# A change to a kernel

A Trainium2 kernel in Tile. Each change is traced through the code before it is run; then its result is given, and at the end why.

## The inputs

From the reference program:

~~~python
D_MODEL = 1024
BATCH = 1
SEQ = 256
DEPTH = 2
DIFF_QK_DIM = 64
DIFF_V_DIM = 2 * DIFF_QK_DIM
N_DIFF_HEADS = (D_MODEL // 2) // DIFF_V_DIM
DIFF_WIDTH = N_DIFF_HEADS * DIFF_V_DIM
SG_GROUP_DIM = 128
N_SG_GROUPS = (D_MODEL // 2) // SG_GROUP_DIM
SG_WIDTH = N_SG_GROUPS * SG_GROUP_DIM
MIX_WIDTH = DIFF_WIDTH + SG_WIDTH
CHUNK = 128
QK_COLS = N_DIFF_HEADS * 2 * DIFF_QK_DIM
IN_COLS = 2 * QK_COLS + DIFF_WIDTH + 2 * SG_WIDTH
ROPE_THETA = 10000.0
Q_BLOCK = 128
N_EXPERT_GROUPS = 4
EXPERTS_PER_GROUP = 8
N_EXPERTS = N_EXPERT_GROUPS * EXPERTS_PER_GROUP
TOP_K_IN_GROUP = 2
D_EXPERT = 512
DEEPNORM_ALPHA = (2.0 * DEPTH) ** 0.25
DEEPNORM_BETA = (8.0 * DEPTH) ** -0.25
LN_EPS = 1e-5
ADA_SCALE = 0.1
kernel_name = "hymba_diffattn_sgmlp_hmoe_deepnorm"
~~~

The reference program's inputs, by name, type and shape:

~~~text
x: float32 [1, 256, 1024]
c: float32 [1, 1024]
w_ada: float32 [2, 1024, 6144]
b_ada: float32 [2, 6144]
w_in: float32 [2, 1024, 2560]
lambda_q1: float32 [2, 64]
lambda_k1: float32 [2, 64]
lambda_q2: float32 [2, 64]
lambda_k2: float32 [2, 64]
subln_g: float32 [2, 128]
sg_ln_g: float32 [2, 4, 128]
sg_ln_b: float32 [2, 4, 128]
w_spatial: float32 [2, 4, 128, 128]
b_spatial: float32 [2, 4, 128]
w_out: float32 [2, 1024, 1024]
ln1_g: float32 [2, 1024]
ln1_b: float32 [2, 1024]
w_group: float32 [2, 1024, 4]
b_group: float32 [2, 4]
w_router: float32 [2, 4, 1024, 8]
b_router: float32 [2, 4, 8]
w_gate: float32 [2, 32, 1024, 512]
w_up: float32 [2, 32, 1024, 512]
w_down: float32 [2, 32, 512, 1024]
ln2_g: float32 [2, 1024]
ln2_b: float32 [2, 1024]
~~~

## The kernel

This version passes the check below. Parts that the changes do not touch are left out, as marked.

~~~python
import math
from contextlib import ExitStack
import concourse.bass as bass
import concourse.tile as tile
from concourse import mybir
from concourse._compat import with_exitstack
F32 = mybir.dt.float32
BF16 = mybir.dt.bfloat16
I32 = mybir.dt.int32
AF = mybir.ActivationFunctionType
ALU = mybir.AluOpType
AX = mybir.AxisListType
PSUM = bass.MemoryType.PSUM
P = 128
SLOTS = 64
RING = 17
UNCOND = 4
EPS = 1e-5
LNEXP = "natural_log_exp_and_others"
OFF = 1024.0
@with_exitstack
def kernel_body(
    ctx: ExitStack,
    tc: tile.TileContext,
    x, c, w_ada, b_ada, w_in, lambda_q1, lambda_k1, lambda_q2, lambda_k2, subln_g,
    sg_ln_g, sg_ln_b, w_spatial, b_spatial, w_out, ln1_g, ln1_b, w_group, b_group,
    w_router, b_router, w_gate, w_up, w_down, ln2_g, ln2_b, rope_cos, rope_sin,
    out,
):
    nc = tc.nc
    V, S, G, T = nc.vector, nc.scalar, nc.gpsimd, nc.tensor
    L = w_in.shape[0]
    D = x.shape[2]
    NT = x.shape[1]
    NTC = NT // P
    KD = D // P
    DE = w_gate.shape[3]
    KF = DE // P
    NE = w_gate.shape[1]
    NG = w_group.shape[2]
    EG = NE // NG
    NQ = NE // 4
    H = 4
    ALPHA = (2.0 * L) ** 0.25
    HALF = D // 2
    ctx.enter_context(tc.manual_schedule())
    ring = ctx.enter_context(tc.tile_pool(name="ring", bufs=1))
    const = ctx.enter_context(tc.tile_pool(name="const", bufs=1))
    small = ctx.enter_context(tc.tile_pool(name="small", bufs=2))
    rows = ctx.enter_context(tc.tile_pool(name="rows", bufs=1))
    pa = ctx.enter_context(tc.tile_pool(name="pa", bufs=2, space=PSUM))
    py = ctx.enter_context(tc.tile_pool(name="py", bufs=4, space=PSUM))
    pm = ctx.enter_context(tc.tile_pool(name="pm", bufs=2, space=PSUM))
    stream = []
    def add(key, src):
        stream.append((key, src))
    def add_k(keys_srcs):
        for hf in range(2):
            for key, w in keys_srcs:
                add(key + (hf,), w.rearrange("(p k) f -> p k f", k=KD)[:, 4 * hf:4 * hf + 4, :])
    def add_ada(l, qs):
        add_k([(("ada", l, q), w_ada[l][:, q * 512:(q + 1) * 512]) for q in qs])
    def add_in(l, secs):
        for s in secs:
            add_k([(("in", l, s), w_in[l][:, s * 512:(s + 1) * 512])])
    def add_out(l):
        for hf in (1, 0):
            for h in range(2):
                add(("out", l, h, hf), w_out[l][hf * 512:(hf + 1) * 512, h * 512:(h + 1) * 512]
                    .rearrange("(k p) f -> p k f", p=P))
    def add_experts(l):
        for e in range(0, NE, 2):
            for nm, w in (("gate", w_gate), ("up", w_up)):
                add_k([((nm, l, e + j), w[l, e + j]) for j in (0, 1)])
            for h in range(2):
                for j in (0, 1):
                    add(("down", l, e + j, h), w_down[l, e + j][:, h * 512:(h + 1) * 512]
                        .rearrange("(k p) f -> p k f", p=P))
    Q_, K_, V_, U_, VS_ = 0, 1, 2, 3, 4
    for l in range(L):
        if l == 0:
            for q in range(4):
                add_ada(0, [q])
            add_in(l, [Q_])
        if l > 0:
            add_ada(l, [4, 5])
            add_in(l, [Q_])
        add_in(l, [K_, VS_, U_, V_])
        if l + 1 < L:
            add_ada(l, [4, 5])
            add_ada(l + 1, [0, 1, 2, 3])
        add_out(l)
        add_ada(l, [6, 7, 8, 9])
        add_ada(l, [10, 11])
        add_experts(l)
    slots = [ring.tile([P, 4 * 512], F32, tag=f"w{i}", name=f"w{i}") for i in range(RING)]
    held = {}
    counts = {}
    done_keys = set()
    pos = {"issued": 0, "done": 0}
    def pump(limit=RING):
        while pos["issued"] < len(stream) and pos["issued"] - pos["done"] < limit:
            key, src = stream[pos["issued"]]
            v = slots[pos["issued"] % RING].rearrange("p (k f) -> p k f", k=4)
            e = key[2] if key[0] in ("gate", "up", "down") else -1
            if e >= UNCOND and len(key) == 4:
                n = nc.values_load(counts[key[1]][0:1, e:e + 1], engines=[mybir.EngineType.SP],
                                   min_val=0, max_val=NT)
                nc.sync.dma_start(v, src, cond=n > 0)
            else:
                nc.sync.dma_start(v, src)
            held[key] = v
            pos["issued"] += 1
    def done(*keys):
        done_keys.update(keys)
        while pos["done"] < len(stream) and stream[pos["done"]][0] in done_keys:
            held.pop(stream[pos["done"]][0])
            pos["done"] += 1
        pump()
    class Work:
        def __init__(self, name, sizes):
            self.stack, self.sizes, self.name = ExitStack(), sizes, name
            self.pool = self.stack.enter_context(tc.tile_pool(name=name, bufs=1))
        def tile(self, shape, dt, tag, name, bufs=None):
            return self.pool.tile(shape, dt, tag=tag, name=f"{name}_{self.name}", bufs=bufs or self.sizes.get(tag, 1))
    def front_pool(l):
        return Work(f"front{l}", {"t2": 3, "aT": 2})
    def moe_pool(l):
        return Work(f"moe{l}", {"XT": 3})
    cT = const.tile([P, KD], F32, name="cT")
    nc.sync.dma_start(cT, c.rearrange("o (p k) -> (o p) k", k=KD))
    X = const.tile([P, NTC, KD, P], F32, name="X")
    fp = front_pool(0)
    xin = fp.tile([P, NTC, D], F32, tag="hT", name="xin")
    def Xn(tci, half=None):
        v = X[:, tci] if half is None else X[:, tci, :, half * 64:(half + 1) * 64]
        return v.rearrange("t k p -> t p k")
    badac = const.tile([P, L, 6, KD], F32, name="badac")
    nc.sync.dma_start(badac, b_ada.rearrange("l (s p k) -> p l s k", s=6, k=KD))
    cos = const.tile([P, NTC, 32], F32, name="cos")
    nc.sync.dma_start(cos, rope_cos.rearrange("(c p) f -> p c f", p=P))
    sin = const.tile([P, NTC, 32], F32, name="sin")
    nc.sync.dma_start(sin, rope_sin.rearrange("(c p) f -> p c f", p=P))
    pump(6)
    for tci in range(NTC):
        nc.sync.dma_start(xin[:, tci, :], x[0, tci * P:(tci + 1) * P, :])
    ident = const.tile([P, P], F32, name="ident")
    G.memset(ident, 0.0)
    G.affine_select(ident, ident, pattern=[[-1, P]], base=0, channel_multiplier=1,
                    compare_op=ALU.not_equal, fill=1.0)
    identb = const.tile([P, P], BF16, name="identb")
    V.tensor_copy(identb, ident)
    maskb = const.tile([P, P], BF16, name="maskb")
    G.memset(maskb, 0.0)
    G.affine_select(maskb, maskb, pattern=[[-1, P]], base=0, channel_multiplier=1,
                    compare_op=ALU.is_ge, fill=-3.0e37)
    onesb = const.tile([P, P], BF16, name="onesb")
    G.memset(onesb, 1.0)
    upper = const.tile([P, P], BF16, name="upper")
    G.memset(upper, 1.0)
    G.affine_select(upper, upper, pattern=[[1, P]], base=0, channel_multiplier=-1,
                    compare_op=ALU.is_gt, fill=0.0)
    iota = const.tile([P, SLOTS], F32, name="iota")
    G.iota(iota, pattern=[[1, SLOTS]], base=-int(OFF), channel_multiplier=0,
           allow_small_or_imprecise_dtypes=True)
    desc = const.tile([P, 8], F32, name="desc")
    G.iota(desc, pattern=[[-1, 8]], base=8, channel_multiplier=0, allow_small_or_imprecise_dtypes=True)
    onec = const.tile([P, 1], F32, name="onec")
    G.memset(onec, 1.0)
    dma = nc.sync.dma_start
    lncol = const.tile([P, 4, L, KD], F32, name="lncol")
    assert L == 2
    R_LN1G, R_LN1B, R_LN2G, R_LN2B, R_ADA, R_SG, R_BS, R_RT, NROW = 0, 2, 4, 6, 8, 12, 14, 15, 16
    rw3 = const.tile([P, D], BF16, name="rw3")
    pick3 = const.tile([P, 32], BF16, name="pick3")
    pick = const.tile([P, 32], F32, name="pick")
    V.tensor_tensor(pick, ident[:, 0:32], ident[:, 64:96], op=ALU.add)
    V.tensor_tensor(pick3, pick, ident[:, 96:128], op=ALU.add)
    rws = const.tile([NROW, 1], F32, name="rws")
    G.memset(rws, ALPHA)
    for r in (R_LN2G + L - 1, R_LN2B + L - 1):
        G.affine_select(rws, rws, pattern=[[0, 1]], base=-r, channel_multiplier=1,
                        compare_op=ALU.not_equal, fill=1.0)
    G.affine_select(rws, rws, pattern=[[0, 1]], base=R_ADA - 1, channel_multiplier=-1,
                    compare_op=ALU.is_ge, fill=1.0)
    fold = const.tile([P, NG + NE], F32, name="fold")
    V.tensor_tensor(fold, ident[:, 0:NG + NE], ident[:, 64:64 + NG + NE], op=ALU.add)
    sublnc = const.tile([P, L], F32, name="sublnc")
    selg = const.tile([P, 2], F32, name="selg")
    for i in range(2):
        V.tensor_tensor(selg[:, i:i + 1], ident[:, 64 * i:64 * i + 1], ident[:, 64 * i + 32:64 * i + 33], op=ALU.add)
    wrs = [const.tile([P, KD, NG + NE], F32, name=f"wr{l}") for l in range(L)]
    lam = const.tile([P, L], F32, name="lam")
    stage = {}
    def lam_init(l):
        return 0.8 - 0.6 * math.exp(-0.3 * l)
    def load_spatial(l, fp):
        wsp = fp.tile([P, 4, P], F32, tag="t2", name=f"wsp{l}")
        (dma if l == 0 else G.dma_start)(wsp, w_spatial[l].rearrange("g t s -> t g s"))
        stage["w", l] = wsp
    def spatial_T(l, fp):
        wsp = stage.pop(("w", l))
        G.affine_select(wsp, wsp, pattern=[[0, 4], [-1, P]], base=0, channel_multiplier=1,
                        compare_op=ALU.is_ge, fill=0.0)
        ps = pm.tile([P, 4, P], F32, tag="m", name=f"wTps{l}")
        for g in range(4):
            T.transpose(ps[:, g, :], wsp[:, g, :], ident)
        wT = fp.tile([P, 4, P], F32, tag="wT", name=f"wT{l}")
        V.tensor_copy(wT, ps)
        return wT
    def setup_loads(fp):
        rw = fp.tile([NROW, D], F32, tag="zu", name="rw")
        stage["rw"] = rw
        V.memset(rw, 0.0)
        dma(rw[R_LN1G:R_LN1G + L], ln1_g)
        dma(rw[R_LN1B:R_LN1B + L], ln1_b)
        dma(rw[R_LN2G:R_LN2G + L], ln2_g)
        dma(rw[R_LN2B:R_LN2B + L], ln2_b)
        dma(rw[R_ADA:R_ADA + 2 * L], b_ada.rearrange("l (h s d) -> (l h) s d", h=2, s=3)[:, 2, :])
        dma(rw[R_SG:R_SG + L, 0:512], sg_ln_g.rearrange("l g f -> l (g f)"))
        dma(rw[R_SG:R_SG + L, 512:1024], sg_ln_b.rearrange("l g f -> l (g f)"))
        dma(rw[R_BS:R_BS + 1], b_spatial.rearrange("(o l) g t -> o (l g t)", o=1))
        dma(sublnc, subln_g.rearrange("l (p o) -> p l o", o=1))
        rb = rw[R_RT:R_RT + 1, 0:L * (NG + NE)].rearrange("o (l n) -> o l n", l=L)
        dma(rb[:, :, 0:NG], b_group.rearrange("(o l) g -> o l g", o=1))
        dma(rb[:, :, NG:], b_router.rearrange("(o l) g e -> o l (g e)", o=1))
        gst = fp.tile([1, 2, 2, L * 64], F32, tag="gr", name="lamst")
        lst = [gst[:, i] for i in range(2)]
        for i, w in enumerate((lambda_q1, lambda_k1, lambda_q2, lambda_k2)):
            dma(lst[i // 2][:, i % 2, :], w.rearrange("(o l) f -> o (l f)", o=1))
        stage["lam"] = lst
        load_spatial(0, fp)
        for i, w in enumerate((ln1_g, ln1_b, ln2_g, ln2_b)):
            dma(lncol[:, i], w.rearrange("l (p k) -> p l k", k=KD))
        for l in range(L):
            st = fp.tile([P, 3 * P], F32, tag="aT", name=f"rst{l}")
            rg = st[:, 0:KD * NG].rearrange("p (k g) -> p k g", g=NG)
            dma(rg, w_group[l].rearrange("(p k) g -> p k g", k=KD))
            G.tensor_copy(wrs[l][:, :, 0:NG], rg)
            rr = st[:, P:P + KD * NE].rearrange("p (g k e) -> p g k e", g=NG, e=EG)
            dma(rr, w_router[l].rearrange("g (p k) e -> p g k e", k=KD))
            G.tensor_copy(wrs[l][:, :, NG:].rearrange("p k (g e) -> p g k e", g=NG), rr)
    def setup_compute():
        lst = stage.pop("lam")
        sm = const.tile([1, 2, L], F32, name="lamsm")
        for i in range(2):
            V.tensor_tensor(lst[i][:, 0, :], lst[i][:, 0, :], lst[i][:, 1, :], op=ALU.mult)
            V.tensor_reduce(sm[:, i, :], lst[i][:, 0, :].rearrange("o (l f) -> o l f", l=L), axis=AX.X, op=ALU.add)
        ex = const.tile([1, 2, L], F32, name="lamex")
        S.activation(ex, sm, AF.Exp)
        lr = const.tile([1, L], F32, name="lamrow")
        V.tensor_tensor(lr, ex[:, 1, :], ex[:, 0, :], op=ALU.subtract)
        for l in range(L):
            V.tensor_scalar_add(lr[:, l:l + 1], lr[:, l:l + 1], -lam_init(l))
        ps = pm.tile([P, 512], F32, tag="m", name="lamps")
        T.matmul(ps[:, 0:L], onec[0:1, :].to_broadcast([1, P]), lr, start=True, stop=True)
        V.tensor_copy(lam, ps[:, 0:L])
    def split_rows(fp):
        rw = stage.pop("rw")
        V.tensor_scalar_mul(rw, rw, rws)
        four = fp.tile([NROW, 4, 32], F32, tag="t2", name="four")
        V.tensor_copy(four, ident[0:NROW, 0:32].unsqueeze(1).to_broadcast([NROW, 4, 32]))
        for c0 in (0, 512):
            sl = slice(c0, c0 + 512)
            ps = pm.tile([P, 512], F32, tag="m", name="rwps")
            T.matmul(ps, four.rearrange("r a b -> r (a b)"), rw[:, sl],
                     start=True, stop=True)
            V.tensor_copy(rw3[:, sl], ps)
            r1 = fp.tile([P, 512], F32, tag="t2", name="rwr")
            V.tensor_tensor(r1, ps, rw3[:, sl], op=ALU.subtract)
            V.tensor_copy(rw3[64:P, sl], r1[64:P])
            V.tensor_tensor(r1[96:P], r1[96:P], rw3[96:P, sl], op=ALU.subtract)
            V.tensor_copy(rw3[96:P, sl], r1[96:P])
    def spread(ps, r, c0, n, start, stop):
        T.matmul(ps, pick3[:, r:r + 1].to_broadcast([P, ps.shape[0]]), rw3[:, c0:c0 + n], start=start, stop=stop)
    csl = const.tile([P, KD], F32, name="csl")
    S.activation(csl, cT, AF.Silu)
    def cs(k):
        return csl[:, k:k + 1].to_broadcast([P, 32])
    S.preload_act_table_set(LNEXP)
    modc = const.tile([P, L, 4, KD], F32, name="modc")
    def ada_add(l, first, raw):
        src = 0 if first == 0 else 3
        V.tensor_tensor(modc[:, l, first:first + 2, :], raw, badac[:, l, src:src + 2, :], op=ALU.add)
    def ada_cols(l, first, base, pool):
        ps = pa.tile([P, 512], F32, tag="a", name=f"ada{l}_{base}")
        for k in range(KD):
            for j in range(4):
                T.matmul(ps[32 * j:32 * j + 32], cs(k), held["ada", l, base + j, k // 4][:, k % 4, :],
                         start=(k == 0), stop=(k == KD - 1))
            if k % 4 == 3:
                done(*[("ada", l, base + j, k // 4) for j in range(4)])
        r = pool.tile([P, 512], F32, tag="t2", name=f"adar{l}_{first}")
        S.copy(r, ps)
        raw = small.tile([P, 2, KD], F32, tag="adaraw", name=f"adaraw{l}_{first}")
        for k0 in (0, 4):
            tp = pm.tile([64, 4, 2, 2, 32], F32, tag="m", name="adaT")
            for k in range(4):
                T.transpose(tp[:, k].rearrange("p w h c -> p (w h c)"), r[:, k0 + k::KD], ident)
            for h in range(2):
                V.tensor_copy(raw[64 * h:64 * h + 64, :, k0:k0 + 4].rearrange("p w k -> p k w"),
                              tp[:, :, :, h, 0])
        ada_add(l, first, raw)
    def ada_cols_first(l, first, base, pool, x_in):
        raw = small.tile([P, 2, KD], F32, tag="adaraw", name=f"adaraw{l}_{first}")
        for q in range(4):
            ps = pa.tile([P, 512], F32, tag="a", name=f"ada{l}_{base}_{q}")
            for hf in range(2):
                w = held["ada", l, base + q, hf]
# ... lines 310 to 313 left out
            r = pool.tile([P, 512], F32, tag="t2", name=f"adar{l}_{first}_{q}")
# ... lines 315 to 318 left out
            for k0 in (0, 4):
                tp = pm.tile([64, 4, 4, 32], F32, tag="m", name="adaT")
# ... lines 321 to 324 left out
    def gate_sum(l, base, which):
        ps = pa.tile([P, 512], F32, tag="a", name=f"gate{l}_{base}")
        for i in range(2):
            spread(ps[64 * i:64 * i + 32], R_ADA + 2 * l + which // 3, i * 512, 512, True, False)
        for k in range(0, KD, 2):
# ... lines 330 to 335 left out
            if k % 4 == 2:
                done(*[("ada", l, base + i, k // 4) for i in range(2)])
        return ps
    def gate_copy(l, which, ps, pool, tag="t2"):
        r = pool.tile([P, 512], F32, tag=tag, name=f"gr{l}_{which}")
        S.copy(r, ps)
        return r
    def gate_finish(full, r):
        for h in range(2):
            ps2 = pm.tile([P, 512], F32, tag="m", name="gtps")
            T.matmul(ps2, selg[:, h:h + 1].to_broadcast([P, P]), r, start=True, stop=True)
            S.activation(full[:, h * 512:(h + 1) * 512], ps2, AF.Identity, bias=onec)
    def rescale_step(h, r, op):
        ps = pm.tile([P, 512], F32, tag="m", name="rsps")
        spread(ps, r, h * 512, 512, True, True)
        for tci in range(NTC):
            V.tensor_tensor(Xn(tci, h), Xn(tci, h), ps.rearrange("t (p k) -> t p k", k=KD), op=op)
    def rescale(rg, rb):
        for h in range(2):
            rescale_step(h, rg, ALU.mult)
            rescale_step(h, rb, ALU.add)
    def affine_cols(l, sub):
        gc = small.tile([P, KD], F32, tag=f"gc{sub}", name=f"gc{l}_{sub}")
        bc = small.tile([P, KD], F32, tag=f"bc{sub}", name=f"bc{l}_{sub}")
        sh, sc = modc[:, l, 2 * sub, :], modc[:, l, 2 * sub + 1, :]
        V.tensor_scalar_add(gc, sc, 1.0)
        if sub == 0 and l == 0:
            V.tensor_copy(bc, sh)
            return gc, bc
        g, b = (lncol[:, 0, l], lncol[:, 1, l]) if sub else (lncol[:, 2, l - 1], lncol[:, 3, l - 1])
        V.tensor_tensor(bc, b, gc, op=ALU.mult)
        V.tensor_tensor(bc, bc, sh, op=ALU.add)
        V.tensor_tensor(gc, gc, g, op=ALU.mult)
        return gc, bc
    def rstd_of(dst, v, scale, shape, nm, meanwhile=None):
        ve = small.tile(shape, F32, tag="rs_v" + nm, name="rsv")
        V.tensor_scalar(ve, v, scale, EPS, op0=ALU.mult, op1=ALU.add)
        y = small.tile(shape, F32, tag="rs_y" + nm, name="rsy")
# ... lines 374 to 377 left out
        t = small.tile(shape, F32, tag="rs_t" + nm, name="rst")
        if shape[1] == 1:
            V.scalar_tensor_tensor(t, y, ve, y, op0=ALU.mult, op1=ALU.mult)
        else:
            V.tensor_tensor(t, y, y, op=ALU.mult)
            V.tensor_tensor(t, t, ve, op=ALU.mult)
        V.tensor_scalar(t, t, -0.5, 1.5, op0=ALU.mult, op1=ALU.add)
        V.tensor_tensor(dst, y, t, op=ALU.mult)
    def mean_rstd(st):
        mv = small.tile([P, 2], F32, tag="mv", name="mv")
        V.bn_aggr(mv, st)
        rs = small.tile([P, 1], F32, tag="rs", name="rs")
        rstd_of(rs, mv[:, 1:2], 1.0, [P, 1], "ln")
        return mv[:, 0:1], rs
    def normalise(tci):
        st = small.tile([P, 2, 6], F32, tag="bnst", name="bnst")
        flat = X[:, tci].rearrange("t k p -> t (k p)")
        for h in range(2):
            V.bn_stats(st[:, h, :], flat[:, h * 512:(h + 1) * 512])
        mu, rs = mean_rstd(st)
        V.tensor_scalar(flat, flat, mu, rs, op0=ALU.subtract, op1=ALU.mult)
    def normalise_psum(tci, ps, st):
        V.bn_stats(st[:, 1, :], ps[1])
        mu, rs = mean_rstd(st)
        nm = small.tile([P, 1], F32, tag="nm", name="nm")
        V.scalar_tensor_tensor(nm, mu, -1.0, rs, op0=ALU.mult, op1=ALU.mult)
        S.activation(Xn(tci, 1), ps[1].rearrange("t (p k) -> t p k", k=KD), AF.Identity, scale=rs, bias=nm)
        V.tensor_scalar(Xn(tci, 0), ps[0].rearrange("t (p k) -> t p k", k=KD), mu, rs,
                        op0=ALU.subtract, op1=ALU.mult)
    def make_hT(dst_k, gc, bc, tci):
        for kk in range(0, KD, 4):
            ps = pm.tile([P, 4, P], F32, tag="m", name="hTps")
            for k in range(4):
                T.transpose(ps[:, k, :], X[:, tci, kk + k, :], ident)
            for i in range(4):
                k = kk + i
                dst = dst_k(k)[:, tci * P:(tci + 1) * P]
                if kk == 0:
                    V.tensor_scalar(dst, ps[:, i, :], gc[:, k:k + 1], bc[:, k:k + 1], op0=ALU.mult, op1=ALU.add)
                else:
                    S.activation(dst, ps[:, i, :], AF.Identity, scale=gc[:, k:k + 1], bias=bc[:, k:k + 1])
    def mixing(l, fp, y_prev, sts):
        hT = fp.tile([P, KD, NT], F32, tag="hT", name="hT")
        def section(l, s, tci):
            ps = pa.tile([P, 512], F32, tag="a", name=f"sec{l}_{s}_{tci}")
            for k in range(KD):
                T.matmul(ps, hT[:, k, tci * P:(tci + 1) * P], held["in", l, s, k // 4][:, k % 4, :],
                         start=(k == 0), stop=(k == KD - 1))
                if tci == NTC - 1 and k % 4 == 3:
                    done(("in", l, s, k // 4))
            return ps
        gc, bc = affine_cols(l, 0)
        if l > 0:
# ... lines 431 to 441 left out
        qk = fp.tile([P, 2, H, NT], F32, tag="qk", name="qk")
        rq = {}
        def rope(ps, which, tci):
            pv = ps.rearrange("t (m h f) -> t m h f", h=2, f=32)
            a = fp.tile([P, 8, 2, 32], F32, tag="t2", name="ropea")
            b = fp.tile([P, 8, 2, 32], F32, tag="t2", name="ropeb")
# ... lines 448 to 456 left out
        def qk_T(which, tci):
            a = rq.pop((which, tci))
            ps = pm.tile([P, H, P], F32, tag="m", name="qkTps")
            for h in range(H):
                T.transpose(ps[:, h, :], a[:, h * P:(h + 1) * P], ident)
            S.copy(qk[:, which, :, tci * P:(tci + 1) * P], ps)
        zv = fp.tile([P, NTC, 512], F32, tag="zv", name="zv")
        def vs_part(tci):
            ps = section(l, VS_, tci)
            S.activation(zv[:, tci, :], ps, AF.Gelu)
        def vs_stats():
            mv = small.tile([P, NTC, 4, 2], F32, tag="sgmv", name="sgmv")
            for tci in range(NTC):
                for g in range(4):
                    st = small.tile([P, 6], F32, tag="sgst", name="sgst")
                    V.bn_stats(st, zv[:, tci, g * P:(g + 1) * P])
                    V.bn_aggr(mv[:, tci, g, :], st)
            rs = small.tile([P, NTC, 4], F32, tag="sgrs", name="sgrs")
            rstd_of(rs.rearrange("p c g -> p (c g)"), mv[:, :, :, 1].rearrange("p c g -> p (c g)"), 1.0,
                    [P, NTC * 4], "sg")
            return mv, rs
        def vs_norm(mv, rs):
            for tci in range(NTC):
                for g in range(4):
                    z = zv[:, tci, g * P:(g + 1) * P]
                    V.tensor_scalar(z, z, mv[:, tci, g, 0:1], rs[:, tci, g:g + 1], op0=ALU.subtract, op1=ALU.mult)
            for c0, op in ((0, ALU.mult), (512, ALU.add)):
                ps = pm.tile([P, 512], F32, tag="m", name="sgps")
                spread(ps, R_SG + l, c0, 512, True, True)
                for tci in range(NTC):
                    V.tensor_tensor(zv[:, tci, :], zv[:, tci, :], ps, op=op)
        kcols = [(0, P), (P, 3 * P)]
        es = {}
        def scores(h):
            s_ps = [py.tile([P, 512], F32, tag="s", name=f"s{h}_{m}") for m in range(2)]
# ... lines 492 to 499 left out
            mx = small.tile([P, 2, 2], F32, tag="mx", name="mx")
            e = fp.tile([P, 2, 3 * P], F32, tag="t2", name=f"e{h}")
            sm = small.tile([P, 2, 2], F32, tag="smx", name="smx")
# ... lines 503 to 521 left out
        def a_T(h):
            e = es.pop(h)
            ps = pm.tile([P, 3, P], F32, tag="m", name="aTps")
            for i in range(3):
                T.transpose(ps[:, i, :], e[:, 0, i * P:(i + 1) * P], ident)
            t = fp.tile([P, 3, P], F32, tag="aT", name=f"aT{h}")
            V.tensor_copy(t, ps)
            aTs[h] = t
        def att(h):
            vh = slice(h * P, (h + 1) * P)
            t = aTs.pop(h)
            T.matmul(ovs[0][:, h, :], t[:, 0, :], vv[:, 0, vh], start=True, stop=True)
            T.matmul(ovs[1][:, h, :], t[:, 1, :], vv[:, 0, vh], start=True, stop=False)
            T.matmul(ovs[1][:, h, :], t[:, 2, :], vv[:, 1, vh], start=False, stop=True)
        def att_norm(ov, qc):
            ss = small.tile([P, H], F32, tag="attss", name="attss")
            at = fp.tile([P, H, P], F32, tag="t2", name=f"at{qc}")
            for h in range(H):
                S.activation(at[:, h, :], ov[:, h, :], AF.Square, accum_out=ss[:, h:h + 1])
            rs = small.tile([P, H], F32, tag="attrs", name="attrs")
            rstd_of(rs, ss, 1.0 / P, [P, H], "at")
            V.tensor_tensor(at, ov, rs.unsqueeze(2).to_broadcast([P, H, P]), op=ALU.mult)
            return at
        def att_T(qc, at):
            ps = pm.tile([P, H, P], F32, tag="m", name="attT")
            for h in range(H):
                T.transpose(ps[:, h, :], at[:, h, :], ident)
            V.tensor_scalar(cat[:, :, qc * P:(qc + 1) * P], ps, sublnc[:, l:l + 1], 1.0 - lam_init(l),
                            op0=ALU.mult, op1=ALU.mult)
        def spatial(wT):
            for n in range(NTC):
                ps = py.tile([P, 512], F32, tag="s", name="mix")
                spread(ps, R_BS, l * 512, 512, True, True)
                for g in range(4):
                    T.matmul(ps[:, g * P:(g + 1) * P], zv[:, n, g * P:(g + 1) * P], wT[:, g, :],
                             start=False, stop=True, skip_group_check=True)
                zn = zu[:, :, n * P:(n + 1) * P]
                V.tensor_tensor(zn, zn, ps.rearrange("c (g t) -> c g t", g=4), op=ALU.mult)
        def u_part(g):
            ps = pa.tile([P, 512], F32, tag="a", name=f"u{g}")
            for k in range(KD):
                T.matmul(ps[:, 0:NT], held["in", l, U_, k // 4][:, k % 4, g * P:(g + 1) * P], hT[:, k, :],
                         start=(k == 0), stop=(k == KD - 1))
                if g == 3 and k % 4 == 3:
                    done(("in", l, U_, k // 4))
            S.activation(zu[:, g, :], ps[:, 0:NT], AF.Gelu)
# ... lines 568 to 573 left out
        zu = fp.tile([P, 4, NT], F32, tag="zu", name="zu")
# ... lines 575 to 586 left out
        if l > 0:
            for h in range(2):
                for r, op in ((R_LN2G, ALU.mult), (R_LN2B, ALU.add)):
                    ps = pm.tile([P, 512], F32, tag="m", name="rsps")
                    spread(ps, r + l - 1, h * 512, 512, True, True)
                    row = fp.tile([P, 512], F32, tag="t2", name="rsrow")
# ... lines 593 to 605 left out
        vv = fp.tile([P, NTC, 512], F32, tag="zv", name="vv")
# ... lines 607 to 612 left out
        ovs = [py.tile([P, 512], F32, tag="s", name=f"att{qc}").rearrange("t (h d) -> t h d", h=H) for qc in range(NTC)]
        cg = fp.tile([P, 2, D], F32, tag="hT", name="cg")
# ... lines 615 to 627 left out
        def wo(tci, h, hf):
            w = held["out", l, h, hf]
            if hf == 1:
                o_ps[tci].append(py.tile([P, 512], F32, tag="s", name=f"wo{tci}{h}"))
            for kk in range(4):
                T.matmul(o_ps[tci][h], (cat, zu)[hf][:, kk, tci * P:(tci + 1) * P], w[:, kk, :],
                         start=(hf == 1 and kk == 0), stop=(hf == 0 and kk == 3))
            if tci == NTC - 1:
                done(("out", l, h, hf))
# ... lines 637 to 648 left out
    def residual(tci, h, ps, gt, pool):
        t = pool.tile([P, 512], F32, tag="t2", name="res")
        V.tensor_tensor(t, ps, gt[:, h * 512:(h + 1) * 512], op=ALU.mult)
        xv = Xn(tci, h)
        V.tensor_tensor(xv, xv, t.rearrange("t (p k) -> t p k", k=KD), op=ALU.add)
    def one_hot_max(lg, n, nm):
        shape = [P, NTC, n]
        m = small.tile([P, NTC, 1], F32, tag="ohm" + nm, name="ohm" + nm)
        V.tensor_reduce(m, lg, axis=AX.X, op=ALU.max)
        oh = small.tile(shape, F32, tag="oh" + nm, name="oh" + nm)
        V.tensor_tensor(oh, lg, m.to_broadcast(shape), op=ALU.is_equal)
        V.tensor_tensor(oh, oh, desc[:, 0:n].unsqueeze(1).to_broadcast(shape), op=ALU.mult)
        f = small.tile([P, NTC, 1], F32, tag="ohf" + nm, name="ohf" + nm)
        V.tensor_reduce(f, oh, axis=AX.X, op=ALU.max)
        V.tensor_tensor(oh, oh, f.to_broadcast(shape), op=ALU.is_equal)
        return m, oh
    def routing(l, wr, fp):
        Xp = fp.tile([P, KD, 3 * NTC * P // 2], F32, tag="Xp", name="Xp")
        parts = Xp.bitcast(BF16).rearrange("t k (a c d) -> t a c k d", a=3, c=NTC)
        rem = []
        for tci in range(NTC):
            S.copy(parts[:, 0, tci], X[:, tci])
            rem.append(fp.tile([P, KD, P], F32, tag=("eo", "XT")[tci], name=f"rem{tci}"))
# ... lines 672 to 674 left out
        hTs = [fp.tile([P, KD // 2, NT], F32, tag="XT", name=f"hT{i}") for i in range(2)]
        def hk(k):
            return hTs[k // 4][:, k % 4]
        for tci in range(NTC):
            S.copy(parts[:, 1, tci], rem[tci])
# ... lines 680 to 682 left out
        NL = NG + NE
        lgT = fp.tile([P, NT], F32, tag="sg", name="lgT")
        G.memset(lgT, 0.0)
        ps = pa.tile([P, 512], F32, tag="a", name="rt")
# ... lines 687 to 692 left out
        ps2 = pa.tile([P, 512], F32, tag="a", name="rt2")
# ... lines 694 to 697 left out
        lg = small.tile([P, NTC, NL], F32, tag="lg", name="lg", bufs=1)
        V.tensor_copy(lg, lgp)
        gsum = gate_sum(l, 10, 5)
        gl = lg[:, :, 0:NG]
        gm, goh = one_hot_max(gl, NG, "g")
        gbs = [goh[:, tci, :].unsqueeze(2).to_broadcast([P, NG, EG]) for tci in range(NTC)]
        sh4 = [P, NTC, NG, EG]
        big = small.tile(sh4, F32, tag="big", name="big", bufs=1)
        for tci in range(NTC):
            V.tensor_tensor(big[:, tci], lg[:, tci, NG:].rearrange("p (g e) -> p g e", g=NG), gbs[tci], op=ALU.mult)
        sel = small.tile([P, NTC, EG], F32, tag="sel", name="sel")
        V.tensor_reduce(sel, big.rearrange("p c g e -> p c e g"), axis=AX.X, op=ALU.add)
# ... lines 710 to 712 left out
        both = small.tile([P, NTC, EG], F32, tag="both", name="both")
        V.tensor_tensor(both, o1, o2, op=ALU.add)
        mk = small.tile(sh4, BF16, tag="mk", name="mk")
        for tci in range(NTC):
            V.tensor_tensor(mk[:, tci], gbs[tci], both[:, tci, :].unsqueeze(1).to_broadcast([P, NG, EG]), op=ALU.mult)
        mkf = mk.rearrange("p c g e -> p c (g e)")
        ps3 = pa.tile([P, 512], F32, tag="a", name="rt3")
# ... lines 720 to 726 left out
        ge = small.tile([P, NTC, NG], F32, tag="ge", name="ge")
        V.tensor_tensor(ge, gl, gm.to_broadcast([P, NTC, NG]), op=ALU.subtract)
        S.activation(ge, ge, AF.Exp)
        d = small.tile([P, NTC, 1], F32, tag="dd", name="dd")
        V.tensor_tensor(d, m2, m1, op=ALU.subtract)
        S.activation(d, d, AF.Exp)
        posm = small.tile([P, NTC, NE], F32, tag="posm", name="posm")
        V.scalar_tensor_tensor(posm, mkf, -OFF, pos_ps, op0=ALU.mult, op1=ALU.add)
        def rest(pool):
            gp = small.tile([P, NTC, 1], F32, tag="gp", name="gp")
            V.tensor_reduce(gp, ge, axis=AX.X, op=ALU.add)
            V.reciprocal(gp, gp)
            w1 = small.tile([P, NTC, 1], F32, tag="w1", name="w1")
# ... lines 740 to 742 left out
            w2 = small.tile([P, NTC, 1], F32, tag="w2", name="w2")
# ... lines 744 to 747 left out
            comb = small.tile(sh4, F32, tag="comb", name="comb")
            for tci in range(NTC):
                V.tensor_tensor(comb[:, tci], gbs[tci], o1[:, tci, :].unsqueeze(1).to_broadcast([P, NG, EG]), op=ALU.mult)
            combf = comb.rearrange("p c g e -> p c (g e)")
            counts[l] = small.tile([1, NE], I32, tag="cn", name="cn")
            V.tensor_copy(counts[l], cnt_ps[0:1, :])
            ovc = small.tile([P, NTC, NE], F32, tag="ovc", name="ovc")
            V.tensor_scalar(ovc, pos_ps, float(SLOTS), None, op0=ALU.is_ge)
            V.tensor_tensor(ovc, ovc, combf, op=ALU.mult)
            cm = small.tile([P, 1], F32, tag="cm", name="cm")
            V.tensor_reduce(cm, cnt_ps, axis=AX.X, op=ALU.max)
            ci = small.tile([P, 1], I32, tag="ci", name="ci")
            V.tensor_copy(ci, cm)
            return combf, ovc, ci
        hTs.clear()
        return gc, bc, Xp, posm, rest, gsum
    def experts(l, gc, bc, Xp, posm, rest, gsum, mp):
        Gs, Ws, XTs = {}, {}, {}
        parts = Xp.bitcast(BF16).rearrange("t k (a c d) -> t a c k d", a=3, c=NTC)
        def selection(q):
            g = mp.tile([P, NTC, 4 * SLOTS], BF16, tag="G", name=f"G{q}")
            for tci in range(NTC):
                sh = [P, 4, SLOTS]
                V.tensor_tensor(g[:, tci, :].rearrange("p (e s) -> p e s", s=SLOTS), iota.unsqueeze(1).to_broadcast(sh),
                                posm[:, tci, 4 * q:4 * q + 4].unsqueeze(2).to_broadcast(sh), op=ALU.is_equal)
            Gs[q] = g
        def weights(q):
            w = mp.tile([P, NTC, 4 * SLOTS], F32, tag="W", name=f"W{q}")
            for tci in range(NTC):
                sh = [P, 4, SLOTS]
                V.tensor_tensor(w[:, tci, :].rearrange("p (e s) -> p e s", s=SLOTS),
                                Gs[q][:, tci, :].rearrange("p (e s) -> p e s", s=SLOTS),
                                comb[:, tci, 4 * q:4 * q + 4].unsqueeze(2).to_broadcast(sh), op=ALU.mult)
            Ws[q] = w
        def gather(q):
            g = Gs[q]
            for j in range(2):
                XTs[2 * q + j] = mp.tile([P, KD, P], F32, tag="XT", name=f"XT{2 * q + j}", bufs=3)
            for kk in range(0, KD, 2):
                ps = pm.tile([P, 2, 2, P], F32, tag="m", name="gps")
# ... lines 788 to 792 left out
                for k in (kk, kk + 1):
                    for j in range(2):
                        dst = XTs[2 * q + j][:, k, :]
                        if kk % 4 == 0:
                            V.tensor_scalar(dst, ps[:, k - kk, j, :], gc[:, k:k + 1], bc[:, k:k + 1],
                                            op0=ALU.mult, op1=ALU.add)
                        else:
                            S.activation(dst, ps[:, k - kk, j, :], AF.Identity,
                                         scale=gc[:, k:k + 1], bias=bc[:, k:k + 1])
        y = [[py.tile([P, 512], F32, tag="s", name=f"y{tci}{h}") for h in range(2)] for tci in range(NTC)]
        wts, eos = {}, {}
        def proj(i, nm):
            xt = XTs[i]
            ps = pa.tile([P, 512], F32, tag="a", name=f"{nm}{i}")
            for k in range(KD):
                for j in range(2):
                    T.matmul(ps[64 * j:64 * j + 64], xt[:, k, 64 * j:64 * j + 64],
                             held[nm, l, 2 * i + j, k // 4][:, k % 4, :], start=(k == 0), stop=(k == KD - 1))
                if k % 4 == 3:
                    done(*[(nm, l, 2 * i + j, k // 4) for j in range(2)])
            return ps
        def scatter(i, tci, hs=(0, 1)):
            wt, eo = wts[i], eos[i]
            for h in hs:
                T.matmul(y[tci][h], wt[:, tci, :], eo[:, h, :],
                         start=(i == 0), stop=(i == NE // 2 - 1))
        def add_x():
            for tci in range(NTC):
                for h in range(2):
                    T.matmul(y[tci][h], ident, Xn(tci, h), start=False, stop=False)
        def w_T(i):
            w = Ws[i // 2]
            ps = pm.tile([P, NTC, P], F32, tag="m", name="wtps")
            for tci in range(NTC):
                T.transpose(ps[:, tci, :], w[:, tci, (i % 2) * P:(i % 2 + 1) * P], ident)
            t = mp.tile([P, NTC, P], F32, tag="wt", name=f"wt{i}", bufs=1)
            S.copy(t, ps)
            wts[i] = t
# ... lines 831 to 834 left out
        gt2 = rows.tile([P, D], F32, tag="row", name=f"gt{l}")
        weights(0)
        for i in range(NE // 2):
            gps = proj(i, "gate")
            sg = mp.tile([P, 512], F32, tag="sg", name=f"sg{i}", bufs=1)
# ... lines 840 to 846 left out
            a = mp.tile([P, 512], F32, tag="a", name=f"act{i}", bufs=1)
# ... lines 848 to 852 left out
            ps = pm.tile([P, KF, P], F32, tag="m", name="atps")
            for kk in range(KF):
                T.transpose(ps[:, kk, :], a[:, kk * P:(kk + 1) * P], ident)
            aT = mp.tile([P, KF, P], F32, tag="aT", name=f"eaT{i}", bufs=1)
# ... lines 857 to 864 left out
            eo = mp.tile([P, 2, 512], F32, tag="eo", name=f"eo{i}", bufs=1)
            eos[i] = eo
            for h in range(2):
                ps = pm.tile([P, 512], F32, tag="m", name="dps")
# ... lines 869 to 873 left out
                V.tensor_tensor(eo[:, h, :], ps, gt2[:, h * 512:(h + 1) * 512], op=ALU.mult)
                done(*[("down", l, 2 * i + j, h) for j in range(2)])
            if i == NE // 2 - 3:
                rescale(R_LN1G + l, R_LN1B + l)
            if i == NE // 2 - 2:
                add_x()
        S.preload_act_table_set(LNEXP)
        st = small.tile([P, NTC, 2, 6], F32, tag="bnst2", name="bnst2")
        for tci in range(NTC):
            scatter(NE // 2 - 1, tci, (0,))
        for tci in range(NTC):
            scatter(NE // 2 - 1, tci, (1,))
        for tci in range(NTC):
            V.bn_stats(st[:, tci, 0, :], y[tci][0])
        sts = [st[:, tci] for tci in range(NTC)]
        return y, sts, ovc, ci, gt2
    def spill(l, gc, bc, Xp, ovc, ci, gt, y, sts, mp):
        n = nc.values_load(ci[0:1, 0:1], min_val=0, max_val=NT)
        with tc.If(n > SLOTS):
            for tci in range(NTC):
                for h in range(2):
                    V.tensor_copy(Xn(tci, h), y[tci][h].rearrange("t (p k) -> t p k", k=KD))
            parts = Xp.bitcast(BF16).rearrange("t k (a c d) -> t a c k d", a=3, c=NTC)
            for k in range(KD):
                ps = pa.tile([P, 512], F32, tag="a", name="ovh")
                for tci in range(NTC):
                    for a in range(3):
                        T.matmul(ps[:, tci * P:(tci + 1) * P], parts[:, a, tci, k, :], identb,
                                 start=(a == 0), stop=(a == 2))
                S.activation(Xp[:, k, 0:NT], ps[:, 0:NT], AF.Identity, scale=gc[:, k:k + 1], bias=bc[:, k:k + 1])
            with tc.For_i(0, NE, 1) as e:
                for kk in range(KF):
                    f0 = kk * P
                    wg = mp.tile([P, KD, P], F32, tag="XT", name="ovg", bufs=3)
                    G.dma_start(wg, w_gate[l][bass.ds(e, 1), :, f0:f0 + P].rearrange(
                        "o (p k) f -> p (o k) f", k=KD))
                    wu = mp.tile([P, KD, P], F32, tag="XT", name="ovu", bufs=3)
                    G.dma_start(wu, w_up[l][bass.ds(e, 1), :, f0:f0 + P].rearrange(
                        "o (p k) f -> p (o k) f", k=KD))
                    wd = mp.tile([P, D], F32, tag="eo", name="ovd", bufs=1)
                    G.dma_start(wd, w_down[l][bass.ds(e, 1), f0:f0 + P, :].rearrange("o p f -> p (o f)"))
                    gps = pa.tile([P, 512], F32, tag="a", name="ovgp")
                    ups = pa.tile([P, 512], F32, tag="a", name="ovup")
                    for ps, w in ((gps, wg), (ups, wu)):
                        for k in range(KD):
                            T.matmul(ps[:, 0:NT], w[:, k, :], Xp[:, k, 0:NT], start=(k == 0), stop=(k == KD - 1))
                    aT = mp.tile([P, NT], F32, tag="sg", name="ova", bufs=1)
                    S.activation(aT, gps[:, 0:NT], AF.Silu)
                    V.tensor_tensor(aT, aT, ups[:, 0:NT], op=ALU.mult)
                    for tci in range(NTC):
                        for h in range(2):
                            T.matmul(y[tci][h], aT[:, tci * P:(tci + 1) * P], wd[:, h * 512:(h + 1) * 512],
                                     start=(kk == 0), stop=(kk == KF - 1))
                for tci in range(NTC):
                    for h in range(2):
                        t = mp.tile([P, 512], F32, tag="t2", name="ovt")
                        V.tensor_scalar_mul(t, y[tci][h], ovc[:, tci, bass.ds(e, 1)])
                        V.tensor_tensor(t, t, gt[:, h * 512:(h + 1) * 512], op=ALU.mult)
                        xv = Xn(tci, h)
                        V.tensor_tensor(xv, xv, t.rearrange("t (p k) -> t p k", k=KD), op=ALU.add)
            for tci in range(NTC):
                for h in range(2):
                    T.matmul(y[tci][h], ident, Xn(tci, h), start=True, stop=True)
                V.bn_stats(sts[tci][:, 0, :], y[tci][0])
    y, sts = None, None
    for l in range(L):
        if l == 0:
            setup_loads(fp)
            pump()
            def x_in():
                for tci in range(NTC):
                    (V.tensor_copy if tci else S.copy)(X[:, tci], xin[:, tci].rearrange("t (p k) -> t k p", k=KD))
            ada_cols_first(0, 0, 0, fp, x_in)
            del xin
        else:
            fp = front_pool(l)
            load_spatial(l, fp)
        mixing(l, fp, y, sts)
        fp.stack.close()
        mp = moe_pool(l)
        gc, bc, Xp, posm, rest, gsum = routing(l, wrs[l], mp)
        y, sts, ovc, ci, gt2 = experts(l, gc, bc, Xp, posm, rest, gsum, mp)
        spill(l, gc, bc, Xp, ovc, ci, gt2, y, sts, mp)
        S.preload_act_table_set(LNEXP)
        if l + 1 == L:
            fg = mp.tile([P, D], F32, tag="XT", name="fing", bufs=3)
            fb = []
            for h in range(2):
                ps = pa.tile([P, 512], F32, tag="a", name="fingps")
                spread(ps, R_LN2G + l, h * 512, 512, True, True)
                S.copy(fg[:, h * 512:(h + 1) * 512], ps)
            for h in range(2):
                fb.append(pm.tile([P, 512], F32, tag="m", name="finbps"))
                spread(fb[h], R_LN2B + l, h * 512, 512, True, True)
            mv = small.tile([P, NTC, 2], F32, tag="fmv", name="fmv")
            for tci in range(NTC):
                V.bn_stats(sts[tci][:, 1, :], y[tci][1])
            for tci in range(NTC):
                V.bn_aggr(mv[:, tci, :], sts[tci])
            rs = small.tile([P, NTC], F32, tag="frs", name="frs")
            os = [mp.tile([P, D], F32, tag="XT", name=f"o{tci}", bufs=3) for tci in range(NTC)]
            pieces = [(tci, h, slice(h * 512, (h + 1) * 512)) for tci in range(NTC) for h in range(2)]
            def centre():
                for tci, h, cs in pieces:
                    V.scalar_tensor_tensor(os[tci][:, cs], y[tci][h], mv[:, tci, 0:1], fg[:, cs],
                                           op0=ALU.subtract, op1=ALU.mult)
            rstd_of(rs, mv[:, :, 1], 1.0, [P, NTC], "fin", centre)
            for tci, h, cs in pieces:
                o = os[tci][:, cs]
                V.scalar_tensor_tensor(o, o, rs[:, tci:tci + 1], fb[h], op0=ALU.mult, op1=ALU.add)
                (nc.sync if h else S).dma_start(out[0, tci * P:(tci + 1) * P, cs], o)
        mp.stack.close()
_INS = ['x', 'c', 'w_ada', 'b_ada', 'w_in', 'lambda_q1', 'lambda_k1', 'lambda_q2', 'lambda_k2', 'subln_g',
        'sg_ln_g', 'sg_ln_b', 'w_spatial', 'b_spatial', 'w_out', 'ln1_g', 'ln1_b', 'w_group', 'b_group',
        'w_router', 'b_router', 'w_gate', 'w_up', 'w_down', 'ln2_g', 'ln2_b']
_OUTS = [((1, 256, 1024), 'float32')]
def _rope_tables(seq, dim):
    import numpy as _np
    inv = 1.0 / (_np.float32(10000.0) ** (_np.arange(0, dim, 2, dtype=_np.float32) / _np.float32(dim)))
    ang = _np.arange(seq, dtype=_np.float32)[:, None] * inv[None, :].astype(_np.float32)
    return _np.cos(ang).astype(_np.float32), _np.sin(ang).astype(_np.float32)
def kernel(**inputs):
    import numpy as _np
    import concourse.bacc as _bacc
    import concourse.tile as _tile
    from concourse import mybir as _mybir
    from concourse.bass_utils import run_bass_kernel_spmd as _run
    nc = _bacc.Bacc("TRN2", target_bir_lowering=False, num_devices=1)
    arrays, args = {}, []
    def take(name, a):
        arrays[f"in_{name}_dram"] = a
        args.append(nc.dram_tensor(f"in_{name}_dram", a.shape, _mybir.dt.from_np(a.dtype),
                                   kind="ExternalInput").ap())
    for name in _INS:
        take(name, _np.ascontiguousarray(inputs[name]))
    cos, sin = _rope_tables(256, 64)
    take("rope_cos", cos)
    take("rope_sin", sin)
    for i, (shape, dtype) in enumerate(_OUTS):
        args.append(nc.dram_tensor(f"out_{i}_dram", shape, _mybir.dt.from_np(_np.dtype(dtype)),
# ... lines 1014 to 1016 left out
    r = _run(nc, [arrays], core_ids=[0])
    return r.results[0]["out_0_dram"]
~~~

## The check

Each version is built for the chip and then run in the instruction-level simulator with its race detector on. The run must end, and the outputs must be finite and agree with the reference within bounds. A version can fail by a data race, a semaphore race, a deadlock, NaN or inf, wrong values, a read of memory that it has not written, or a refusal by the build. The simulator fills memory that was never written with NaN and refuses most reads of bytes that still belong to an earlier tile. Tile gives a tile its slot at its first write; tiles of one tag take their slots in the order in which the code first writes them, while other ready work may be reordered; a deadlock over slots is found when the kernel is built. The race detector takes semaphore waits and drains, with what follows from them, as order. Queue order serves between TensorE's matmuls and transposes, except in the row-tile case below; on another engine it does not order a compute instruction's write after an earlier compute instruction's read, whatever the distance. It also counts as data races, when nothing orders them, two engines on one PSUM bank and 32-partition quadrant, reads included; two matmuls from different row tiles of one tiling mode into one bank and quadrant; and two Pool instructions in which different Q7 cores both read or both write the same 16 partitions, the cores being counted from each operand's start partition. A wait on an engine's compute instruction covers its earlier compute instructions. Most reads of SBUF or PSUM bytes last written under another tensor's name are refused, padding included.

## Change 1, to the kernel above

~~~diff
--- before.py
+++ after.py
@@ -98,6 +98,7 @@
     counts = {}
     done_keys = set()
     pos = {"issued": 0, "done": 0}
+    later = []
     def pump(limit=RING):
         while pos["issued"] < len(stream) and pos["issued"] - pos["done"] < limit:
             key, src = stream[pos["issued"]]
@@ -111,6 +112,9 @@
                 nc.sync.dma_start(v, src)
             held[key] = v
             pos["issued"] += 1
+            for d, s_ in later[:3]:
+                nc.sync.dma_start(d, s_)
+            del later[:3]
     def done(*keys):
         done_keys.update(keys)
         while pos["done"] < len(stream) and stream[pos["done"]][0] in done_keys:
@@ -167,7 +171,8 @@
     G.iota(desc, pattern=[[-1, 8]], base=8, channel_multiplier=0, allow_small_or_imprecise_dtypes=True)
     onec = const.tile([P, 1], F32, name="onec")
     G.memset(onec, 1.0)
-    dma = nc.sync.dma_start
+    def dma(dst, src):
+        later.append((dst, src))
     lncol = const.tile([P, 4, L, KD], F32, name="lncol")
     assert L == 2
     R_LN1G, R_LN1B, R_LN2G, R_LN2B, R_ADA, R_SG, R_BS, R_RT, NROW = 0, 2, 4, 6, 8, 12, 14, 15, 16
@@ -196,7 +201,10 @@
         return 0.8 - 0.6 * math.exp(-0.3 * l)
     def load_spatial(l, fp):
         wsp = fp.tile([P, 4, P], F32, tag="t2", name=f"wsp{l}")
-        (dma if l == 0 else G.dma_start)(wsp, w_spatial[l].rearrange("g t s -> t g s"))
+        if l == 0:
+            dma(wsp, w_spatial[l].rearrange("g t s -> t g s"))
+        else:
+            G.dma_start(wsp, w_spatial[l].rearrange("g t s -> t g s"))
         stage["w", l] = wsp
     def spatial_T(l, fp):
         wsp = stage.pop(("w", l))
@@ -232,14 +240,18 @@
         load_spatial(0, fp)
         for i, w in enumerate((ln1_g, ln1_b, ln2_g, ln2_b)):
             dma(lncol[:, i], w.rearrange("l (p k) -> p l k", k=KD))
+        copies = []
+        def reorder(l, rg, rr):
+            G.tensor_copy(wrs[l][:, :, 0:NG], rg)
+            G.tensor_copy(wrs[l][:, :, NG:].rearrange("p k (g e) -> p g k e", g=NG), rr)
         for l in range(L):
             st = fp.tile([P, 3 * P], F32, tag="aT", name=f"rst{l}")
             rg = st[:, 0:KD * NG].rearrange("p (k g) -> p k g", g=NG)
             dma(rg, w_group[l].rearrange("(p k) g -> p k g", k=KD))
-            G.tensor_copy(wrs[l][:, :, 0:NG], rg)
             rr = st[:, P:P + KD * NE].rearrange("p (g k e) -> p g k e", g=NG, e=EG)
             dma(rr, w_router[l].rearrange("g (p k) e -> p g k e", k=KD))
-            G.tensor_copy(wrs[l][:, :, NG:].rearrange("p k (g e) -> p g k e", g=NG), rr)
+            copies.append(lambda l=l, rg=rg, rr=rr: reorder(l, rg, rr))
+        return copies
     def setup_compute():
         lst = stage.pop("lam")
         sm = const.tile([1, 2, L], F32, name="lamsm")
@@ -938,8 +950,10 @@
     y, sts = None, None
     for l in range(L):
         if l == 0:
-            setup_loads(fp)
+            copies = setup_loads(fp)
             pump()
+            for f in copies:
+                f()
             def x_in():
                 for tci in range(NTC):
                     (V.tensor_copy if tci else S.copy)(X[:, tci], xin[:, tci].rearrange("t (p k) -> t k p", k=KD))
~~~

### Trace

1. The diff in order.
 - `later = []` is new beside `pos`.
 - In `pump`, each ring DMA issued is now followed by up to three DMAs from `later`, which are then deleted.
 - `dma` no longer issues anything: it appends `(dst, src)` to `later`.
 - `load_spatial` splits into a deferred load for l == 0 (tag "t2") and an unchanged `G.dma_start` for l == 1.
 - In `setup_loads`, the four Pool copies out of `rst0` and `rst1` (tag "aT", bufs 2) into `wrs` move into lambdas, returned as `copies`.
 - In the layer loop, `copies` run after `pump()`. No shape, pool size or PSUM bank changes.

2. How many entries reach `later`? From `setup_loads`: ln1_g, ln1_b, ln2_g and ln2_b rows give 4. `b_ada` makes 5, the two `sg_ln` loads 7, `b_spatial` 8, `sublnc` 9, and the two `rb` loads 11. Four lambda vectors make 15, `wsp0` 16, four `lncol` loads 20. Two loads for each of two layers of `rst` make 24.

3. How many does the `pump()` after `setup_loads` drain? The earlier `pump(6)` ran before any printed `dma` call, so `later` was empty; it left issued = 6, done = 0. `pump()` has limit 17, and its loop runs while issued - done < 17.
 - Stream length: layer 0 opens with 8 ada entries, 2 for Q, 8 for K, VS, U and V, and more, so the stream does not run out before 17.
 - First trip: issued goes 6 to 7, slot w6; the three rows ln1_g, ln1_b, ln2_g go out.
 - Fifth trip: slot w10; entries 12 to 14 (numbered from 0), the last three lambda loads, go out.
 - Eighth trip: slot w13; entries 21 to 23 go out, ending with the `w_router` load of layer 1.
 - Trips nine to eleven fill w14 to w16 with `later` empty.
 24 entries against a capacity of 33: nothing remains when `pump()` returns.

4. Does a consumer come before its DMA is traced? Within `setup_loads` the only compute left is `V.memset(rw, 0.0)`. The `G.tensor_copy` calls that would have read `rst` too early are exactly the ones moved. `for f in copies: f()` stands after `pump()`, so each read of `rg` and `rr` follows its write in the traced order, and the automatic dependency tracking has a writer to wait on. `split_rows`, `setup_compute`, `spatial_T` and `affine_cols` are reached from `ada_cols_first` or `mixing` at the earliest, both called after `pump()`. Part of `ada_cols_first` is left out, but it too starts after the drain.

5. Padding rows of `rw`: is the memset still before the row loads? `V.memset(rw, 0.0)` is traced in `setup_loads`; the row loads are traced in `pump()`. They overlap in bytes, so the first row load waits for VectorE. Rows such as 15 beyond the biases still receive zeros and nothing later clears loaded data.

6. Could that wait close a cycle on the SP queue? The first three row loads now sit between w6 and w7, and everything after them on SP waits behind them. The memset's predecessors on VectorE are the `identb`, `pick`, `pick3`, `fold` and `selg` operations, which depend on `ident` and its Pool producers. None needs w6 or any later ring load. VectorE therefore reaches the memset unaided, and SP goes on.
 The ring loads themselves touch w6 to w16 for the first time, with no earlier owner to release. The x loads and `cT` were issued before either. No cycle arises.

7. Slot order under tags. "t2" has three slots; `wsp0` is first written in trip six (entry 15), before any `adar`, `four` or `ropea` tile is written, as previously. "aT" has two slots; `rst0` is written in trip seven (entries 20 on follow `lncol`), `rst1` in trip eight, the same order as their `tile()` calls. Neither needs the other's release, because there are two slots. "gr" holds `lamst` and "zu" holds `rw`; nothing else of those tags is written in between.

8. Do the lambdas keep the "aT" slots occupied? `copies` and `f` stay bound in `kernel_body`, with views of `rst0` and `rst1`, while `a_T` later needs "aT". If release followed Python references, that would stall. The printed code rules that reading out: `gt2` of layer 0 stays bound in `kernel_body` while `experts(1)` writes a new `gt` in `rows`, tag "row", bufs 1. Likewise `gsum` stays bound by the caller in a two-buffer "a" tag while `gps` and the up projection need their own banks. So the release depends on the recorded accessors of a tile, whose last ones here are the Pool copies, long before `a_T`.

9. Python scoping. `del later[:3]` deletes a slice of the closed-over list and does not rebind `later`, so it stays a free variable. The loop names `d, s_` are local to `pump`. The lambda binds `l`, `rg` and `rr` as defaults, so each copy targets its own layer rather than the last. `reorder` does the group part and then the router part, with the former views: 32 columns from 0, and 256 from 128, ending at 384 = 3 * P. The bytes are the same.

10. Does interleaving on SP rely on queue order? The Trainium skill's DMA page says completion is not FIFO per issuing engine and that a dependent access needs the completion semaphore. The deferred loads write `rw` rows, `lst`, `sublnc`, `lncol`, `wsp` and `rst` parts, pairwise disjoint, and none reads another's destination. R_RT's group and router columns are disjoint (0:NG and NG:). Each consumer is traced later and gets its own wait from the framework.

11. Pool neighbours. The four copies follow each other: reads of `rst`, writes of `wrs`, all from partition 0 over 128 partitions, so each Q7 core stays on its own 16 partitions. The next printed Pool user, `affine_select` on `wsp0`, touches other bytes, again from partition 0. The Trainium skill's stale-read warning concerns partitions written by a different core, which does not occur.

12. Is any printed load lost by being deferred without a later pump? The l == 1 spatial load keeps `G.dma_start`; output stores use `nc.sync` and `S` directly; spill loads use `G`. No printed `dma(...)` call stands outside `setup_loads` and the l == 0 branch. The omitted lines in `mixing` and elsewhere cannot be checked for one.

13. Weighing: the count drains fully, traced order keeps every writer ahead of its reader, and slot and queue order hold. The riskiest new access is the Pool read of `rst0` and `rst1` in `reorder`, closed by `copies` being run after `pump()`, whose eighth trip issues the last of the 24 loads. The forecast is a pass.

Verdict before the run: it passes the check (chance of passing: 95 in 100).

### Result

The version passed the check.

## Why change 1 passed

A near version read memory that it had not written, or went out of bounds:

~~~text
RuntimeError: Attempt to read data for sbuf tensor rst1_front0_174 (id: 54) accessed memory that's uninitialized
~~~

From that version to this one:

~~~diff
--- before.py
+++ after.py
@@ -113,7 +113,7 @@
             held[key] = v
             pos["issued"] += 1
-            for d, s_ in later[:2]:
+            for d, s_ in later[:3]:
                 nc.sync.dma_start(d, s_)
-            del later[:2]
+            del later[:3]
     def done(*keys):
         done_keys.update(keys)
~~~

The risky spot is the Pool copies, which read `rst0` and `rst1` just after `pump()`. Their loads are no longer issued where `dma(...)` stands; they go out only as ring loads are issued. `pump(6)` has already issued six, and `RING = 17`, so this `pump()` makes 11 trips. `setup_loads` queues 24 entries, and the last two are `rst1`'s group and router loads. With `for d, s_ in later[:3]` and `del later[:3]` the capacity is 33, so the eighth trip issues the last entries and `later` is empty before `for f in copies: f()`. Each copy then follows its writer in the traced order and can be given a wait on it.

The near version has `later[:2]`: 11 trips issue 22 entries. Both `rst1` loads stay queued, and only a later `pump` from `done` could issue them, after the copies of `rst1`. Its message names `rst1_front0` as uninitialized, exactly the tile whose two loads are left over. The counts come from the code; the refusal of a read of unwritten memory comes from the checker.

On a chip. No chip run of this version is shown, and a pass in the simulator leaves that open.

The trace in hindsight. The forecast was right. Step 3 decided it, with the count from step 2: 24 entries against a capacity of 33. Recounting gives the same: trip five issues entries 12 to 14, trip six starts with `wsp0` at entry 15, trip seven ends with `rst0`'s group load at entry 20, and trip eight issues 21 to 23. Steps 4 and 12 rest partly on left-out lines of `ada_cols_first` and `mixing`. Step 8 infers slot release from other tiles that stay bound, and some of the lines that write them are left out. The pass settles for the checker that the held views cause no stall, that the row loads behind the memset close no cycle, and that no needed load stays queued.

To carry over. When loads are queued and issued a few per trip of another loop, multiply the trips left before the first reader by the number per trip and compare that with the queue length; the entries left over name the tile that is read unwritten.
